# A change to a kernel

A Trainium2 kernel in raw Bass for eight cores. Each change is traced through the code before it is run; then its result is given, and at the end why.

## The inputs

From the reference program:

~~~python
D_MODEL = 1024
BATCH = 1
SEQ = 512
DEPTH = 1
CHUNK = 64
Q_BLOCK = 128
DSA_WIDTH = D_MODEL // 2
DSA_HEAD_DIM = 64
DSA_HEADS = DSA_WIDTH // DSA_HEAD_DIM
IDX_HEADS = 8
IDX_DIM = 64
TOPK_MAX = 256
HG_WIDTH = D_MODEL - DSA_WIDTH
HG_DK = 128
HG_HEADS = HG_WIDTH // HG_DK
HG_DV = HG_WIDTH // HG_HEADS
D_FF = ((8 * D_MODEL // 3 + 255) // 256) * 256
ALPHA = (2.0 * DEPTH) ** 0.25
BETA = (8.0 * DEPTH) ** -0.25
LN_EPS = 1e-5
RMS_EPS = 1e-6
SPLIT_SIZES = (DSA_WIDTH, DSA_WIDTH, DSA_WIDTH, IDX_HEADS * IDX_DIM, IDX_DIM, IDX_HEADS,
               HG_HEADS * HG_DK, HG_HEADS * HG_DK, HG_WIDTH, HG_WIDTH)
D_PROJ = sum(SPLIT_SIZES)
kernel_name = "hybrid_dsa_hgrn2_deepnorm_block"
_drawn_inputs = setup_inputs
def setup_inputs(seed: int = 0) -> dict:
    key = jax.random.key(seed)
    keys = jax.random.split(key, 16)
    f32 = jnp.float32
    x = jax.random.normal(keys[0], (BATCH, SEQ, D_MODEL), f32)
    col_scale = []
    for j, s in enumerate(SPLIT_SIZES):
        col_scale.append(jnp.full((s,), BETA if j in (2, 8) else 1.0, f32))
    col_scale = jnp.concatenate(col_scale)
    w_in = jax.random.normal(keys[1], (DEPTH, D_MODEL, D_PROJ), f32) * (D_MODEL ** -0.5) * col_scale
    w_out = jax.random.normal(keys[2], (DEPTH, D_MODEL, D_MODEL), f32) * (D_MODEL ** -0.5) * BETA
    hg_lb_logits = 0.1 * jax.random.normal(keys[3], (DEPTH + 1, HG_HEADS * HG_DK), f32)
    hg_norm_g = 1.0 + 0.02 * jax.random.normal(keys[4], (DEPTH, HG_WIDTH), f32)
    ln1_g = 1.0 + 0.02 * jax.random.normal(keys[5], (DEPTH, D_MODEL), f32)
    ln1_b = 0.02 * jax.random.normal(keys[6], (DEPTH, D_MODEL), f32)
    w_gate = jax.random.normal(keys[7], (DEPTH, D_MODEL, D_FF), f32) * (D_MODEL ** -0.5) * BETA
    w_up = jax.random.normal(keys[8], (DEPTH, D_MODEL, D_FF), f32) * (D_MODEL ** -0.5) * BETA
    w_down = jax.random.normal(keys[9], (DEPTH, D_FF, D_MODEL), f32) * (D_FF ** -0.5) * BETA
    ln2_g = 1.0 + 0.02 * jax.random.normal(keys[10], (DEPTH, D_MODEL), f32)
    ln2_b = 0.02 * jax.random.normal(keys[11], (DEPTH, D_MODEL), f32)
    return {"x": x, "w_in": w_in, "w_out": w_out, "hg_lb_logits": hg_lb_logits,
            "hg_norm_g": hg_norm_g, "ln1_g": ln1_g, "ln1_b": ln1_b, "w_gate": w_gate,
            "w_up": w_up, "w_down": w_down, "ln2_g": ln2_g, "ln2_b": ln2_b}
def setup_inputs(seed=0):
    import zlib
    import numpy as np
    out = dict(_drawn_inputs(seed))
    spreads = {}
    factors = {'hg_lb_logits': 3.249,
     'hg_norm_g': 8.0,
     'ln1_g': 2.694,
     'ln1_b': 2.732,
     'ln2_g': 2.921,
     'ln2_b': 2.83}
    for name, (base, spread) in spreads.items():
        noise = np.random.default_rng([zlib.crc32(name.encode()), seed]).standard_normal(out[name].shape)
        drawn = base * np.exp(spread * noise) if base else spread * noise
        out[name] = __import__('jax').numpy.asarray(drawn.astype(out[name].dtype))
    for name, factor in factors.items():
        out[name] = (out[name] * factor).astype(out[name].dtype)
    return out
~~~

## The kernel

This version passes the check below. Parts that the changes do not touch are left out, as marked.

~~~python
from contextlib import ExitStack
import concourse.bass as bass
from concourse import mybir
F32 = mybir.dt.float32
F32R = mybir.dt.float32r
I32 = mybir.dt.int32
ALU = mybir.AluOpType
ACT = mybir.ActivationFunctionType
CORES = 8
P = 128
SEQ, D = 512, 1024
OWN = SEQ // CORES
PRIOR = SEQ - OWN
TILES = SEQ // P
KT = D // P
HEADS, DH = 8, 64
PAIRS = HEADS // 2
TOPK = 128
HG = 4
CH = 64
PRIOR_CHUNKS = PRIOR // CH
FF = 2816
FT = FF // P
ALPHA = 2.0 ** 0.25
LN_EPS, RMS_EPS = 1e-5, 1e-6
IDX_SCALE = (64 ** -0.5) * (8 ** -0.5)
NEG = -3.0e38
TAKEN = -3.4e38
FAR = -1.0e30
LEVELS = [32, 16, 8, 4, 2, 1]
NL = len(LEVELS)
assert OWN == CH == DH
CHUNKS = [(c, min(512, FF - c)) for c in range(0, FF, 512)]
IQ, HQ, DQ, HGATE = range(4)
OWN_COLUMNS = ((1536, 2120), (0, 3656))
OUT_TILES = [4, 5, 6, 7, 0, 1, 2, 3]
FFN_TILES = [0, 1, 4, 5, 2, 3, 6, 7]
def ffn_tiles(c):
    return 2 * 512 // CHUNKS[c][1]
SLABS = ([("in", "ik", 2048, 72)]
         + [("own", 0, i) for i in range(KT // 2)]
         + [("in", "dk", 512, 256), ("in", "dk", 768, 256)]
         + [("own", 1, i) for i in range(KT // 2)]
         + [("in", "dv", 0, 256), ("in", "dv", 1, 256), ("x", "y", 0, 256), ("x", "y", 1, 256)]
         + [("value", 3144, 0), ("value", 3144, 1)]
         + [("out", i) for i in range(KT // 2)]
         + [("ffn", c, i) for c in range(len(CHUNKS)) for i in range(KT // ffn_tiles(c))]
         + [("down", q) for q in range(FT // 2)])
NS = len(SLABS)
NDOWN = FT // 2
SPLIT = [n for n, s in enumerate(SLABS) if s[0] in ("in", "x")]
OWN_SLABS = [n for n, s in enumerate(SLABS) if s[0] == "own"]
VALUE0 = SLABS.index(("value", 3144, 0))
OUT0 = SLABS.index(("out", 0))
DOWN0 = SLABS.index(("down", 0))
FFN_SLABS = [[n for n, s in enumerate(SLABS) if s[:2] == ("ffn", c)] for c in range(len(CHUNKS))]
RING = 13
SCRATCH = 1024
DECAYED, SCORED, LOGITS, TURNED = "decayed", "scored", "logits", "turned"
DK1 = SLABS.index(("in", "dk", 768, 256))
USED = [n for n in range(OWN_SLABS[-1] + 1) if n != DK1] + [DK1] + list(range(OWN_SLABS[-1] + 1, NS))
FREED = [(s, None) for s in range(RING)]
# ... lines 63 to 74 left out
PLACES = RING + 9
def slot_of(n):
    return FREED[n][0]
def loaded(n):
    return 16 * sum(1 for m in range(n + 1) if slot_of(m) == slot_of(n))
UNITS = [(k, u, SLABS[n][1]) for k, n in enumerate(SPLIT) for u in range(2 if SLABS[n][3] == 256 else 1)]
OF_KIND = {kind: [j for j, v in enumerate(UNITS) if v[2] == kind] for _, _, kind in UNITS}
NU = len(UNITS)
IK_BANK, IW_BANK = 4, 5
DV_BANK = (1, 2, 3, 0)
Y_BANK = (4, 7, 4, 7)
SUM_BANK = ((5, 1), (5, 6))
FIRST = [(0, 1), (1, 2), (2, 3), (3, 4), (4, 6), (6, 8)]
X_BY_DVE = 4
PIECE_OF = [i for i, (a, b) in enumerate(FIRST) for _ in range(a, b)]
X1T_BANK = (7, 4, 2, 3)
NORM_PIECES = ((0, 128), (128, 256), (256, 512))
AT_BANK = [2 * (h // 4) + h % 2 for h in range(HEADS)]
AT_HALF = [(0, 1, 1, 0)[h % 4] for h in range(HEADS)]
def slab_arrays(w_in, w_out, w_gate, w_up, w_down):
    import numpy as np
    rows = {"in": w_in[0].reshape(KT, P, -1), "out": w_out[0].reshape(KT, P, -1), "gate": w_gate[0].reshape(KT, P, -1),
            "up": w_up[0].reshape(KT, P, -1), "down": w_down[0].reshape(FT, P, -1)}
    made = {"in": [], "ik": [], "out": [], "ffn": [], "down": []}
    def beside(a, b):
        return np.stack([a, b], axis=1).transpose(2, 0, 1, 3).reshape(P, -1)
    for s in SLABS:
        if s[1] == "dv":
            made["in"].append(rows["in"][4 * s[2]:4 * s[2] + 4, :, 1024:1536].transpose(1, 0, 2).reshape(P, -1))
        elif s[0] == "in":
            w = rows["in"][:, :, s[2]:s[2] + s[3]]
            w = w.transpose(1, 0, 2)
            made["ik" if s[1] == "ik" else "in"].append(w.reshape(P, -1))
        elif s[0] == "value":
            made["in"].append(rows["in"][4 * s[2]:4 * s[2] + 4, :, s[1]:s[1] + 512].transpose(1, 0, 2).reshape(P, -1))
        elif s[0] == "own":
            two = rows["in"][2 * s[2]:2 * s[2] + 2]
            made["in"].append(beside(*(two[:, :, c:c + 512] for c in OWN_COLUMNS[s[1]])))
        elif s[0] == "out":
            two = rows["out"][OUT_TILES[2 * s[1]:2 * s[1] + 2]]
            made["out"].append(beside(two[:, :, 0:512], two[:, :, 512:D]))
        elif s[0] == "ffn":
            (c, w), n = CHUNKS[s[1]], ffn_tiles(s[1])
            tiles = FFN_TILES[n * s[2]:n * s[2] + n]
            made["ffn"].append(beside(rows["gate"][tiles][:, :, c:c + w], rows["up"][tiles][:, :, c:c + w]))
        elif s[0] == "down":
            two = rows["down"][2 * s[1]:2 * s[1] + 2]
            made["down"].append(beside(two[:, :, 0:512], two[:, :, 512:D]))
    return {name: np.ascontiguousarray(np.stack(v)) for name, v in made.items()}
def array_of(n):
    def name(m):
        kind = SLABS[m][0]
        return "ik" if SLABS[m][1] == "ik" else "in" if kind in ("own", "value") else kind
    return name(n), sum(1 for m in range(n) if name(m) == name(n))
def build(nc, first, x_own, absent, columns, params, slabs, out):
    with ExitStack() as ctx:
        def sem(name):
            return ctx.enter_context(nc.semaphore(name))
        top = [SCRATCH + 128]
        def at(name, shape, dt, offset):
            return nc.alloc_sbuf_tensor_at(name, shape, dt, offset=offset)
        def keep(name, shape, dt=F32):
            size = 4
            for s in shape[1:]:
                size *= s
            t = at(name, shape, dt, top[0])
            top[0] += (size + 31) // 32 * 32
            assert top[0] <= 229344, (name, top[0])
            return t
        ctx.enter_context(nc.sbuf_tensor("arena", [P, 56500], F32))
# ... lines 145 to 148 left out
        gone = keep("gone", [P, SEQ])
        neg_slope = keep("neg_slope", [P, PAIRS])
        small_t = keep("small_t", [P, 28])
        lb_l = small_t[:, 0:8].rearrange("p (l h) -> p l h", h=HG)
# ... lines 153 to 156 left out
        one_lb = keep("one_lb", [P, HG])
        iw2 = keep("iw2", [P, PAIRS])
        iw_parts = keep("iw_parts", [P, 2, PAIRS])
        top8 = keep("top8", [P, 8])
        nmax = keep("nmax", [P, PAIRS])
        rsum = keep("rsum", [P, PAIRS])
        rinv = keep("rinv", [P, PAIRS])
        chunk_sum = keep("chunk_sum", [P, HG, PRIOR_CHUNKS])
        stats = keep("stats", [P, 2, 4, 6])
# ... lines 166 to 185 left out
        GT = keep("GT", [P, HG, SEQ])
        yT_at = top[0]
        yT = keep("yT", [P, KT, HG * OWN])
        kT_at = top[0]
        kT = keep("kT", [P, PAIRS, SEQ])
        v_at = top[0]
        vN = keep("vN", [P, TILES, 512])
        bm_at = top[0]
        probs = keep("probs", [P, PAIRS, SEQ])
        own_q_at = top[0]
        own_q = keep("own_q", [P, PAIRS, OWN])
        ik2_at = top[0]
        ik2 = keep("ik2", [P, SEQ])
# ... lines 199 to 206 left out
        AT = keep("AT", [P, TILES, HG, OWN])
        AT_lo = at("AT_lo", [P, TILES, HG * OWN], F32R, AT_at)
        AT_hi = at("AT_hi", [P, TILES, HG * OWN], F32R, hq_at)
        o_rms = keep("o_rms", [P, 2])
        hgT = keep("hgT", [P, HG, OWN])
        aT = at("aT", [P, PAIRS, OWN], F32, own_q_at)
        first_raw = at("first_raw", [P, KT, 1024], F32, kk_at)
        hf_raw, x_raw = first_raw[:, :, 0:512], first_raw[:, :, 512:1024]
# ... lines 215 to 220 left out
        E = at("E", [P, NL, HG, OWN], F32, yT_at)
        pT = at("pT", [P, PAIRS, TILES, P], F32, xT_at)
        ik_lo = at("ik_lo", [P, SEQ], F32R, ik2_at)
        ik_hi = at("ik_hi", [P, SEQ], F32R, bm_at + 4096)
        iq_parts = at("iq_parts", [P, PAIRS, 2, OWN], F32R, bm_at + 6144)
        iq_hi = at("iq_hi", [P, PAIRS, OWN], F32R, score_at)
        own_n = at("own_n", [P, 512], F32, bm_at + 2048)
        x1 = at("x1", [P, 512], F32, ik2_at)
# ... lines 229 to 239 left out
        ps = ctx.enter_context(nc.psum_tensor("ps", [P, 8, 512], F32))
# ... lines 241 to 251 left out
        own_copied, own_ps, own_out = sem("own_copied"), sem("own_ps"), sem("own_out")
        iw_ready, iw_summed, ik_ready = sem("iw_ready"), sem("iw_summed"), sem("ik_ready")
        ik_hi_done, ik_lo_done, iq_step = sem("ik_hi_done"), sem("ik_lo_done"), sem("iq_step")
        idx_done, rel_done, acc_done, acc_shifted = (sem(s) for s in ("idx_done", "rel_done", "acc_done", "acc_shifted"))
        topk_step, mask_ready, mask_spread, bias_ready = (
            sem(s) for s in ("topk_step", "mask_ready", "mask_spread", "bias_ready"))
        lb_step, lb_exp = sem("lb_step"), sem("lb_exp")
        f_done, kk_done, ln_done, G_done = sem("f_done"), sem("kk_done"), sem("ln_done"), sem("G_done")
        suffix, own_kept, R_done, R_exp, kd_mul = (sem(s) for s in ("suffix", "own_kept", "R_done", "R_exp", "kd_mul"))
        prior_ps, prior_out = sem("prior_ps"), sem("prior_out")
        lev_sub, lev_exp, lev_mul, lev_ps, A_step = (
            sem(s) for s in ("lev_sub", "lev_exp", "lev_mul", "lev_ps", "A_step"))
        qg_exp, qg_mul = sem("qg_exp"), sem("qg_mul")
        A_hi_done, A_lo_done = sem("A_hi_done"), sem("A_lo_done")
        sq_done, rms_root, rms_done, o_normed, o_turned = (
            sem(s) for s in ("sq_done", "rms_root", "rms_done", "o_normed", "o_turned"))
        ln_root = sem("ln_root")
        hg_scaled, r_step = sem("hg_scaled"), sem("r_step")
        qk_done, masked, exp_done, rinv_done, normed = (
            sem(s) for s in ("qk_done", "masked", "exp_done", "rinv_done", "normed"))
        pT_done, pT_out, pv_done, aT_out = sem("pT_done"), sem("pT_out"), sem("pv_done"), sem("aT_out")
        sums_open, seeded, sum_half, ln_step, ln_norm = (sem(s) for s in ("sums_open", "seeded", "sum_half", "ln_step", "ln_norm"))
        stats_done, stats_spread = sem("stats_done"), sem("stats_spread")
        x1T_ps, x1T_act, x1T_dve, x1_step = sem("x1T_ps"), sem("x1T_act"), sem("x1T_dve"), sem("x1_step")
        silu_done, h_done, hT_out = (sem(s) for s in ("silu_done", "h_done", "hT_out"))
        last_step, stored = sem("last_step"), sem("stored")
        block = ctx.enter_context(nc.Block())
        def raw(n):
            s = slot_of(n)
            return ring[s][:] if s < RING else more[s - RING][:]
        def wait_slab(eng, n):
            eng.wait_ge(slab_loaded[slot_of(n)], loaded(n))
        def wait_used(eng, n):
            if n == SPLIT[0]:
                eng.wait_ge(iw_done, 1)
            elif n in SPLIT:
                eng.wait_ge(unit_done, sum(1 for k, _, _ in UNITS if SPLIT[k] <= n))
            else:
                eng.wait_ge(slab_used, sum(1 for m in range(n + 1) if m not in SPLIT))
        def wait_x_hi(eng, kt):
            if kt < X_BY_DVE:
                eng.wait_ge(x_hi_dve, kt + 1)
            else:
                eng.wait_ge(xT_hi_done, kt + 1 - X_BY_DVE)
        def ik_raw(n):
            return raw(n)[:, 0:KT * 72].rearrange("p (k c) -> p k c", c=72)[:, :, 0:DH]
        def ik_parts(w):
            v = w.rearrange("p (k c) -> p k c", c=P)
            return v[:, :, 0:DH], v[:, :, DH:P]
        def unit_bank(j):
            kind = UNITS[j][2]
            if kind == "ik":
                return IK_BANK
            if kind in ("dv", "y"):
                return {"dv": DV_BANK, "y": Y_BANK}[kind][OF_KIND[kind].index(j)]
            return j % 2
        def level_home(l):
            return 7, 128 * (l // 2)
        def blocks(t, m):
            v = t.rearrange("p h (b t) -> p (h b) t", t=2 * m)
            return v[:, :, 0:m], v[:, :, m:2 * m]
        @block.sync
        def _(sp):
            def load(n):
                before = FREED[n][1]
                if before == DECAYED:
                    sp.wait_ge(kd_mul, 1)
                elif before == SCORED:
                    sp.wait_ge(prior_ps, 1)
                elif before == LOGITS:
                    sp.wait_ge(qk_done, 2)
                elif before == TURNED:
                    sp.wait_ge(pT_done, PAIRS)
                elif before is not None:
                    wait_used(sp, before)
                name, row = array_of(n)
                size = slabs[name].shape[2]
                sp.dma_start(raw(n)[:, 0:size], slabs[name][row]).then_inc(slab_loaded[slot_of(n)], 16)
            for i, (a, b) in enumerate(FIRST):
                rows = first[a * P:b * P, :].rearrange("(p r) c -> p r c", r=b - a)
                sp.dma_start(first_raw[:, a:b, :], rows).then_inc(first_loaded[i], 16)
            sp.dma_start(small_t[:], columns).then_inc(small_loaded, 16)
            own_rows, parameters = ([n for n, f in enumerate(FREED[:NS]) if f[1] == e] for e in (DECAYED, VALUE0 + 1))
            for n in range(OWN_SLABS[KT // 2]):
                load(n)
            sp.dma_start(gone[0:OWN, :], absent.partition_broadcast(OWN).rearrange("p a s -> p (a s)")
                         ).then_inc(gone_loaded, 16)
            for n in range(OWN_SLABS[KT // 2], own_rows[0]):
                load(n)
            sp.wait_ge(idx_done, PAIRS)
            sp.dma_start(x1[:], x_own).then_inc(res_loaded, 16)
            for n in range(own_rows[0], parameters[0]):
                load(n)
            sp.wait_ge(unit_done, OF_KIND["y"][1] + 1)
            sp.dma_start(norms[:].rearrange("p n c -> p (n c)"), params).then_inc(par_loaded, 16)
            for n in range(parameters[0], NS):
                load(n)
            sp.wait_ge(last_step, 3)
            sp.dma_start(out[:, 0:256], x1[:, 0:256]).then_inc(stored, 16)
            sp.wait_ge(stored, 32)
        @block.tensor
        def _(pe):
            mm, turn = nc.tensor.matmul, nc.tensor.transpose
            def three(o, a_hi, a_lo, b_hi, b_lo, first, end):
                mm(o, a_hi, b_hi, start=first, stop=False)
                mm(o, a_hi, b_lo, start=False, stop=False)
                return mm(o, a_lo, b_hi, start=False, stop=end)
            def keep_warm(count):
                for _ in range(count):
                    mm(ps[:, 3, 0:P], ident[:], ident[:], start=True, stop=True)
            def unit(j, tiles=range(KT)):
                k, u, kind = UNITS[j]
                s = slot_of(SPLIT[k])
                pe.wait_ge(lo_done, k + 1)
                if kind == "dk":
                    pe.wait_ge(hf_out, HG)
                if kind == "y" and j < OF_KIND["y"][2]:
                    pe.wait_ge(masked, 1 if j == OF_KIND["y"][0] else PAIRS)
                elif j >= 2:
                    pe.wait_ge(unit_out, j - 1)
                hi, lo = w_hi[:, k % 2, :], ring_lo[s][:]
                if kind == "y":
                    pe.wait_ge(A_lo_done, 1)
                    for part in range(2):
                        for i in range(TILES):
                            c = slice(i * 512 + (2 * u + part) * P, i * 512 + (2 * u + part + 1) * P)
                            last = three(ps[:, unit_bank(j), 256 * part:256 * part + 256], hi[:, c], lo[:, c],
                                         AT_hi[:, i, :], AT_lo[:, i, :], i == 0, i == TILES - 1)
                elif kind == "ik":
                    for kt in range(KT):
                        both = ik_w[:, kt * P:(kt + 1) * P]
                        mm(ps[:, IK_BANK, :], both, xT_hi[:, kt, :], start=kt == 0, stop=False)
                        last = mm(ps[:, IK_BANK, :], both, xT_lo[:, kt, :], start=False, stop=kt == KT - 1)
                else:
                    for kt in tiles:
                        c = slice((2 * kt + u) * P, (2 * kt + u + 1) * P)
                        last = three(ps[:, j % 2, :], hi[:, c], lo[:, c], xT_hi[:, kt, :], xT_lo[:, kt, :],
                                     kt == 0, kt == KT - 1)
                if KT - 1 in tiles:
                    last.then_inc(unit_done, 1)
            def value_products(kts):
                for kt in kts:
# ... lines 394 to 396 left out
                    for i in range(TILES):
                        if kt == 0:
                            if i == 1:
                                pe.wait_ge(own_copied, 2)
                            elif i == 2:
                                pe.wait_ge(own_out, HGATE + 1)
                            else:
                                pe.wait_ge(unit_out, OF_KIND["dk"][2 if i == 0 else 3] + 1)
                        last = three(ps[:, DV_BANK[i], :], xT_hi[:, kt, i * P:(i + 1) * P], xT_lo[:, kt, i * P:(i + 1) * P],
                                     w_hi[:, k % 2, c], ring_lo[slot_of(SPLIT[k])][:, c], kt == 0, kt == KT - 1)
# ... lines 407 to 427 left out
            def index_weights():
                wait_slab(pe, SPLIT[0])
                pe.wait_ge(xo_ready, 1)
                for kt in range(KT):
                    half = kt % 2
                    last = mm(ps[OWN * half:OWN * (half + 1), IW_BANK, 0:8], xo[:, kt, :],
                              raw(SPLIT[0])[:, kt * 72 + DH:kt * 72 + 72], start=kt < 2, stop=kt >= KT - 2)
                last.then_inc(iw_done, 1)
            def beside(o_bank, n, cols, rows, first, end, fresh=()):
                wait_slab(pe, n)
                for kk, stationary in enumerate(rows):
                    if fresh and fresh[kk] % 4 < 2:
                        pe.wait_ge(x1T_act, (0, 1, 4, 5).index(fresh[kk]) + 1)
                    elif fresh:
                        pe.wait_ge(x1T_dve, (2, 3, 6, 7).index(fresh[kk]) + 1)
                    for half in range(2):
                        last = mm(ps[OWN * half:OWN * (half + 1), o_bank, 0:cols], stationary,
                                  raw(n)[:, (2 * kk + half) * cols:(2 * kk + half + 1) * cols],
                                  start=first and kk == 0, stop=end and kk == len(rows) - 1)
                last.then_inc(slab_used, 1)
            def own_products(p, parts=range(KT // 2)):
                pe.wait_ge(xo_ready, 1)
                if p:
                    pe.wait_ge(own_copied, p)
                else:
                    pe.wait_ge(hf_out, HG)
                for i in parts:
                    beside(2, OWN_SLABS[p * KT // 2 + i], 512, [xo[:, kt, :] for kt in (2 * i, 2 * i + 1)],
                           i == 0, i == KT // 2 - 1)
            def own_turned(p):
                pe.wait_ge(own_copied, p + 1)
                if p:
                    pe.wait_ge(own_out, HQ + 1)
                for g in range(4):
                    last = turn(ps[:, 3, g * P:(g + 1) * P], own_n[:, g * P:(g + 1) * P], ident[:])
                last.then_inc(own_ps, 1)
            def four_heads(keys, h0, done):
                for h in range(h0, h0 + 4):
                    a, b = DH * (h % 2), OWN * AT_HALF[h]
                    last = mm(ps[b:b + OWN, 4 + AT_BANK[h], :], own_q[a:a + DH, h // 2, :], keys(a, h // 2),
                              start=True, stop=True)
                last.then_inc(done, 1)
            def index():
                pe.wait_ge(iq_step, 5)
                pe.wait_ge(ik_lo_done, 1)
                pe.wait_ge(iw_ready, 1)
                for g in range(PAIRS):
                    two = iq_parts[:, g, :, :]
                    mm(ps[:, 4 + g, :], two, ik_hi[:], start=True, stop=False)
                    mm(ps[:, 4 + g, :], two, ik_lo[:], start=False, stop=True).then_inc(idx_done, 1)
            def prior_scores():
                pe.wait_ge(kd_mul, 1)
                pe.wait_ge(qg_mul, 1)
                pe.wait_ge(acc_done, PAIRS)
                for i in range(TILES):
                    for h in range(HG):
                        c = 256 * (i % 2) + OWN * h
                        for half in range(min(P, PRIOR - P * i) // OWN):
                            a = P * i + OWN * half
                            last = mm(ps[OWN * half:OWN * (half + 1), 4 + i // 2, c:c + OWN], kkT[:, h, a:a + OWN],
                                      qgT[:, h, :], start=True, stop=True)
                last.then_inc(prior_ps, 1)
            def levels():
# ... lines 491 to 495 left out
                for pair in range(NL // 2):
                    bank, c = level_home(2 * pair)
                    for h in range(HG):
                        for l in (2 * pair, 2 * pair + 1):
                            m, b = LEVELS[l], OWN * (l % 2)
                            X = E[:, l, h, :]
# ... lines 502 to 505 left out
            def values():
                wait_slab(pe, VALUE0)
                wait_slab(pe, VALUE0 + 1)
                pe.wait_ge(masked, PAIRS)
                for g in range(2):
                    for kt in range(KT):
                        if g == 0 and kt % 2 == 0:
                            pe.wait_ge(unit_out, OF_KIND["y"][kt // 2] + 1)
                        for h in (2 * g, 2 * g + 1):
                            b, c = OWN * (h % 2), kt % 4 * 512 + h * P
                            last = mm(ps[b:b + OWN, 6, g * P:(g + 1) * P], yT[:, kt, h * OWN:(h + 1) * OWN],
                                      raw(VALUE0 + kt // 4)[:, c:c + P], start=kt == 0, stop=kt == KT - 1)
                        if g == 1 and kt % 4 == 3:
                            last.then_inc(slab_used, 1)
            def turn_values():
                pe.wait_ge(o_normed, 2)
                for g in range(2):
                    last = turn(ps[:, 6, 256 + g * P:256 + (g + 1) * P], o_n[:, g, :], ident[:])
                last.then_inc(o_turned, 1)
            def logits():
                pe.wait_ge(own_out, DQ + 1)
                pe.wait_ge(unit_out, OF_KIND["dk"][3] + 1)
                pe.wait_ge(prior_out, 1)
                pe.wait_ge(A_step, 1 + NL)
                for h0 in (0, 4):
                    four_heads(lambda a, g: kT[a:a + DH, g, :], h0, qk_done)
            def turn_p(g):
                pe.wait_ge(normed, g + 1)
                if g >= 2:
                    pe.wait_ge(pT_out, g - 1)
                for j in range(TILES):
                    last = turn(ps[:, 2 + g % 2, j * P:(j + 1) * P], probs[:, g, j * P:(j + 1) * P], ident[:])
                last.then_inc(pT_done, 1)
            def weighted_values(g):
                pe.wait_ge(pT_out, 2 * (g // 2) + 2)
                bank = 4 if g < 2 else 7
                pe.wait_ge(masked, 1 if g < 2 else PAIRS)
                pe.wait_ge(unit_out, OF_KIND["dv"][3] + 1)
                for j in range(TILES):
                    for h in (2 * g, 2 * g + 1):
                        b, q = OWN * (h % 2), OWN * AT_HALF[h]
                        last = mm(ps[b:b + OWN, bank, (g % 2) * OWN:(g % 2 + 1) * OWN], vN[:, j, h * DH:(h + 1) * DH],
                                  pT[:, AT_BANK[h], j, q:q + OWN], start=(j == 0), stop=(j == TILES - 1))
                last.then_inc(pv_done, 1)
            def open_sums(s):
                if s:
                    pe.wait_ge(ln_norm, len(NORM_PIECES))
                else:
                    pe.wait_ge(ident_r_ready, 1)
                    pe.wait_ge(masked, PAIRS)
                    pe.wait_ge(unit_out, OF_KIND["y"][2] + 1)
                for part in range(2):
                    one = ident_r[:]
                    mm(ps[:, SUM_BANK[s][part], 0:256].rearrange("p (a b) -> p a b", b=P), one,
                       one.unsqueeze(1).broadcast_to([P, 2, P]), start=True, stop=False).then_inc(sums_open, 1)
            def sums(s, n, rows, end):
                wait_slab(pe, n)
                for part in range(2):
                    for kk, stationary in enumerate(rows):
                        for half in range(2):
                            a = (2 * kk + half) * 512 + 256 * part
                            last = mm(ps[OWN * half:OWN * (half + 1), SUM_BANK[s][part], 0:256], stationary, raw(n)[:, a:a + 256],
                                      start=False, stop=end and kk == len(rows) - 1)
                    if end and part == 0:
                        last.then_inc(sum_half, 1)
                last.then_inc(slab_used, 1)
            def mix(i):
                if i == 0:
                    pe.wait_ge(seeded, 1)
                    pe.wait_ge(masked, PAIRS)
                    pe.wait_ge(r_step, 1)
                if i >= 2:
                    pe.wait_ge(aT_out, i - 1)
                sums(0, OUT0 + i, [(hgT if i < 2 else aT)[:, kt % 4, :] for kt in OUT_TILES[2 * i:2 * i + 2]], i == KT // 2 - 1)
            pe.wait_ge(ident_ready, 1)
            keep_warm(11)
            dk, y = (OF_KIND[kind] for kind in ("dk", "y"))
            first_units()
            unit(OF_KIND["ik"][0])
            index_weights()
            own_products(0)
            unit(dk[0])
            own_turned(0)
            unit(dk[1])
            index()
            own_products(1)
            unit(dk[2])
            own_turned(1)
            unit(dk[3])
            value_products((0, 1))
            prior_scores()
            levels()
            value_products((2, 3))
            logits()
            value_products((4, 5, 6, 7))
            for i in range(4):
                unit(y[i])
            pe.wait_ge(unit_out, OF_KIND["dv"][2] + 1)
            turn_p(0)
            turn_p(1)
            open_sums(0)
            values()
            turn_p(2)
            turn_p(3)
            weighted_values(0)
            weighted_values(1)
            turn_values()
            weighted_values(2)
            weighted_values(3)
            mix(0)
            mix(1)
            mix(2)
            mix(3)
            keep_warm(7)
            for k in range(4):
                pe.wait_ge(ln_norm, min(k, 2) + 1)
                turn(ps[:, X1T_BANK[k], 0:P], x1n[:, k * P:(k + 1) * P], ident[:]).then_inc(x1T_ps, 1)
            def ffn(c):
                if c >= 2:
                    pe.wait_ge(h_done, c - 1)
                n, slabs_of = ffn_tiles(c), FFN_SLABS[c]
                for i, m in enumerate(slabs_of):
                    tiles = FFN_TILES[n * i:n * i + n]
                    beside(c % 2, m, CHUNKS[c][1], [x1T[:, kt, :] for kt in tiles], i == 0, i == len(slabs_of) - 1,
                           tiles if c == 0 else ())
            for c in range(len(CHUNKS)):
                ffn(c)
                if c == 0:
                    open_sums(1)
            for q in range(NDOWN):
                if q == 0:
                    pe.wait_ge(seeded, 2)
                pe.wait_ge(hT_out, 8 * ((2 * q + 1) // 4 + 1))
                sums(1, DOWN0 + q, [hT[:, f, :] for f in (2 * q, 2 * q + 1)], q == NDOWN - 1)
        @block.scalar
        def _(act):
            def cp(o, i, scale=1.0):
                return nc.scalar.activation(o, i, ACT.Copy, scale=scale)
            def split_hi(k):
                n = SPLIT[k]
                wait_slab(act, n)
                if k >= 3:
                    wait_used(act, SPLIT[k - 2])
                elif k:
                    act.wait_ge(hf_done, HG)
                if SLABS[n][1] == "ik":
                    ins = cp(ik_parts(ik_w[:])[0], ik_raw(n))
                else:
                    ins = cp(w_hi[:, k % 2, :], raw(n))
                ins.then_inc(hi_done, 1)
# ... lines 656 to 663 left out
            def out_of(j):
                k, u, kind = UNITS[j]
                g = OF_KIND[kind].index(j)
                if kind == "dv" and g < TILES - 1:
                    act.wait_ge(dv_done, g + 1)
                else:
                    act.wait_ge(unit_done, j + 1)
                src = ps[:, unit_bank(j), :]
                if kind == "ik":
                    cp(ik2[0:OWN, :], src[0:OWN, :])
                    cp(half_sum[0:OWN, :], src[OWN:P, :]).then_inc(unit_out, 1)
                elif kind == "dk":
                    cp(kT[:, g, :], src).then_inc(unit_out, 1)
                elif kind == "dv":
                    if g == 0:
                        act.wait_ge(mask_ready, 1)
                    cp(vN[:, g, :], src).then_inc(unit_out, 1)
                else:
                    cp(yT[:, 2 * g:2 * g + 2, :], src.rearrange("p (i f) -> p i f", i=2)).then_inc(unit_out, 1)
            def own_copy(p):
                wait_used(act, OWN_SLABS[(p + 1) * KT // 2 - 1])
                if p:
                    act.wait_ge(own_ps, p)
                cp(own_n[:], ps[:, 2, :]).then_inc(own_copied, 1)
            def turned_of(which):
                return ps[:, 3, :].rearrange("p (g k q) -> p g k q", k=2, q=OWN)[:, :, which % 2, :]
            def to_heads(p, scale):
                act.wait_ge(own_ps, p // 2 + 1)
                if p == DQ:
                    act.wait_ge(idx_done, PAIRS)
                cp(own_q[:], turned_of(p), scale).then_inc(own_out, 1)
            def load_table(function):
                nc.scalar.activation(warm[:], eps_ln[:], function)
            def seed():
                act.wait_ge(sums_open, 4)
                act.wait_ge(x1_step, 2)
                for part in range(2):
                    last = cp(ps[:, SUM_BANK[1][part], 0:256], x1[:, 256 * part:256 * (part + 1)], ALPHA)
                last.then_inc(seeded, 1)
            def exps(g):
                act.wait_ge(masked, g + 1)
                nc.scalar.activation(probs[:, g, :], probs[:, g, :], ACT.Exp, bias=nmax[:, g:g + 1], scale=-1.0,
                                     accum_out=rsum[:, g:g + 1]).then_inc(exp_done, 1)
            def turned_p(g):
                act.wait_ge(pT_done, g + 1)
                cp(pT[:, g, :, :].rearrange("p j q -> p (j q)"), ps[:, 2 + g % 2, :]).then_inc(pT_out, 1)
            dk, dv, y = (OF_KIND[kind] for kind in ("dk", "dv", "y"))
            for h in range(HG):
                act.wait_ge(hf_done, h + 1)
                nc.scalar.activation(kkT[:, h, :], ps[:, h, :], ACT.Sigmoid).then_inc(hf_out, 1)
            out_of(OF_KIND["ik"][0])
            act.wait_ge(iw_done, 1)
            for half in range(2):
                for odd in range(2):
                    last = cp(iw_parts[OWN * half:OWN * (half + 1), odd, :],
                              ps[OWN * odd:OWN * (odd + 1), IW_BANK, half:8:2], IDX_SCALE)
            last.then_inc(iw_ready, 1)
            split_hi(1)
            act.wait_ge(ik_ready, 2)
            cp(ik_hi[:], ik2[:]).then_inc(ik_hi_done, 1)
            for h in range(HG):
                act.wait_ge(kk_done, h + 1)
                nc.scalar.activation(GT[:, h, :], GT[:, h, :], ACT.Ln).then_inc(ln_done, 1)
            own_copy(0)
            out_of(dk[0])
# ... lines 729 to 731 left out
            out_of(dk[1])
            for g in range(PAIRS):
                act.wait_ge(idx_done, g + 1)
                if g >= 2:
                    act.wait_ge(acc_done, g - 1)
                nc.scalar.activation(rel[:, g % 2, :], ps[:, 4 + g, :], ACT.Relu).then_inc(rel_done, 1)
            act.wait_ge(acc_done, PAIRS)
            cp(half_sum[0:OWN, :], acc[OWN:P, :]).then_inc(acc_shifted, 1)
            split_hi(3)
# ... lines 741 to 748 left out
            to_heads(DQ, DH ** -0.5)
            nc.scalar.activation(hgT[:], turned_of(HGATE), ACT.Silu).then_inc(own_out, 1)
            out_of(dk[3])
            split_hi(4)
            act.wait_ge(prior_ps, 1)
            cp(AT[:, 0:2, :, :].rearrange("p i h t -> p (i h t)"), ps[:, 4, :])
            cp(AT[:, 2, :, :].rearrange("p h t -> p (h t)"), ps[:, 5, 0:256])
            cp(AT[0:OWN, 3, :, :].rearrange("p h t -> p (h t)"), ps[0:OWN, 5, 256:512]).then_inc(prior_out, 1)
            act.wait_ge(prior_out, 1)
            act.wait_ge(A_step, 1 + NL)
            cp(AT_hi[:], AT[:].rearrange("p i h t -> p i (h t)")).then_inc(A_hi_done, 1)
            split_hi(5)
            act.wait_ge(mask_ready, 2)
            cp(gone[OWN:P, :], gone[0:OWN, :]).then_inc(mask_spread, 1)
            exps(0)
            exps(1)
            exps(2)
            exps(3)
            split_hi(6)
            for i in range(TILES):
                out_of(dv[i])
            out_of(y[0])
            load_table(ACT.Sqrt)
            for i in range(1, 4):
                out_of(y[i])
            turned_p(0)
            turned_p(1)
            wait_used(act, VALUE0 + 1)
            for g in range(2):
                last = nc.scalar.activation(o_sq[:, g, :], ps[:, 6, g * P:(g + 1) * P], ACT.Square,
                                            accum_out=o_rms[:, g:g + 1])
            last.then_inc(sq_done, 1)
            act.wait_ge(sq_done, 1)
            nc.scalar.activation(o_rms[:], o_rms[:], ACT.Sqrt, scale=1.0 / P, bias=eps_rms[:, 0:1]).then_inc(rms_root, 1)
            turned_p(2)
            turned_p(3)
            for part in range(2):
                act.wait_ge(pv_done, 2 * part + 2)
                cp(aT[:, 2 * part:2 * part + 2, :].rearrange("p g q -> p (g q)"), ps[:, (4, 7)[part], 0:128]
                   ).then_inc(aT_out, 1)
            def root(s):
                act.wait_ge(ln_step, 2 * s + 1)
                nc.scalar.activation(rstd[:, s:s + 1], moments[:, s, 1:2], ACT.Sqrt, bias=eps_ln[:, 0:1]
                                     ).then_inc(ln_root, 1)
            def spread_stats(s):
                act.wait_ge(stats_done, 2 * s + 2)
                cp(stats[0:OWN, s, 2:4, :], stats[OWN:P, s, 0:2, :]).then_inc(stats_spread, 1)
            spread_stats(0)
            root(0)
            for kt in (0, 1, 4, 5):
                k = kt % 4
                act.wait_ge(x1T_ps, k + 1)
                nc.scalar.activation(x1T[:, kt, :], ps[:, X1T_BANK[k], OWN * (kt // 4):OWN * (kt // 4 + 1)], ACT.Identity,
                                     scale=g1_t[:, kt:kt + 1], bias=b1_t[:, kt:kt + 1]).then_inc(x1T_act, 1)
            load_table(ACT.Silu)
            def silu(c):
                w = CHUNKS[c][1]
                wait_used(act, FFN_SLABS[c][-1])
                if c >= 2:
                    act.wait_ge(h_done, c - 1)
                nc.scalar.activation(silu_n[OWN:P, c % 2, 0:w], ps[0:OWN, c % 2, 0:w], ACT.Silu).then_inc(silu_done, 1)
# ... lines 810 to 819 left out
        def _(dve):
            V = nc.vector
            def split_lo(k):
                n = SPLIT[k]
                dve.wait_ge(hi_done, k + 1)
                if SLABS[n][1] == "ik":
                    hi, lo = ik_parts(ik_w[:])
                    V.tensor_tensor(lo, ik_raw(n), hi.bitcast(F32), ALU.subtract).then_inc(lo_done, 1)
                    return
                V.tensor_tensor(ring_lo[slot_of(n)][:], raw(n), w_hi[:, k % 2, :].bitcast(F32), ALU.subtract
                                ).then_inc(lo_done, 1)
# ... lines 831 to 877 left out
            for t, c in enumerate(reversed(range(PRIOR_CHUNKS))):
                if t == 0:
                    ins = V.tensor_copy(chunk_sum[:, :, c], G4[:, :, c, CH - 1])
                else:
                    dve.wait_ge(suffix, t)
                    ins = V.tensor_tensor(chunk_sum[:, :, c], chunk_sum[:, :, c + 1], G4[:, :, c, CH - 1], ALU.add)
# ... lines 884 to 888 left out
            for odd in range(2):
                rows = slice(OWN * odd, OWN * (odd + 1))
                V.tensor_copy(iq_parts[0:OWN, :, odd, :], iq_hi[rows, :, :]).then_inc(iq_step, 1)
                V.tensor_tensor(iq_parts[OWN:P, :, odd, :], own_q[rows, :, :], iq_hi[rows, :, :].bitcast(F32), ALU.subtract
                                ).then_inc(iq_step, 1)
            split_lo(2)
            dve.wait_ge(iw_ready, 1)
            V.tensor_tensor(iw2[:], iw_parts[:, 0, :], iw_parts[:, 1, :], ALU.add).then_inc(iw_summed, 1)
            dve.wait_ge(iw_summed, 1)
            for g in range(PAIRS):
                dve.wait_ge(rel_done, g + 1)
                if g == 0:
                    ins = V.tensor_scalar(acc[:], rel[:, 0, :], iw2[:, 0:1], None, ALU.mult)
                else:
                    dve.wait_ge(acc_done, g)
                    ins = V.scalar_tensor_tensor(out=acc[:], in0=rel[:, g % 2, :], scalar=iw2[:, g:g + 1], in1=acc[:],
# ... lines 905 to 915 left out
            def spread_levels():
# ... lines 917 to 920 left out
                for l, m in enumerate(LEVELS):
                    bank, c = level_home(l)
                    rows = slice(OWN * (l % 2), OWN * (l % 2) + OWN)
                    dve.wait_ge(A_step, l + 1)
                    dst = AT[OWN:P, TILES - 1, :, :].rearrange("p h (b t) -> p h b t", t=2 * m)[:, :, :, m:2 * m]
                    msk = level_mask[OWN:P, l, :].rearrange("p (b t) -> p b t", t=m).unsqueeze(1
                          ).broadcast_to([OWN, HG, CH // (2 * m), m])
                    src = ps[rows, bank, c:c + 128].rearrange("p (h b t) -> p h b t", h=HG, t=m)
                    V.copy_predicated(out=dst, mask=msk, data=src).then_inc(A_step, 1)
            def low_scores():
                dve.wait_ge(A_hi_done, 1)
                V.tensor_tensor(AT_lo[:], AT[:].rearrange("p i h t -> p i (h t)"), AT_hi[:].bitcast(F32), ALU.subtract
                                ).then_inc(A_lo_done, 1)
            taken = [0]
            def select_keys(count):
                for t in range(taken[0], min(taken[0] + count, TOPK // 4)):
                    dve.wait_ge(topk_step, t + 2)
                    if t % 2 == 0:
                        V.max(out=top8[0:OWN, :], in_=score[0:OWN, :]).then_inc(topk_step, 1)
                    else:
                        V.match_replace(out=score[0:OWN, :], in_to_replace=top8[0:OWN, :], in_values=score[0:OWN, :],
                                        imm_value=TAKEN).then_inc(topk_step, 1)
                taken[0] += count
# ... lines 944 to 953 left out
            V.tensor_scalar(score[0:OWN, :], score[0:OWN, :], TAKEN, FAR, ALU.not_equal, ALU.mult).then_inc(bias_ready, 1)
            dve.wait_ge(bias_ready, 1)
            V.tensor_tensor(gone[0:OWN, :], score[0:OWN, :], gone[0:OWN, :], ALU.add).then_inc(mask_ready, 1)
            split_lo(5)
            dve.wait_ge(mask_spread, 1)
            for g in range(PAIRS):
                V.scalar_tensor_tensor(out=probs[:, g, :], in0=dist[:], scalar=neg_slope[:, g:g + 1], in1=gone[:],
                                       op0=ALU.mult, op1=ALU.add).then_inc(bias_ready, 1)
            for g in range(PAIRS):
                dve.wait_ge(qk_done, g // 2 + 1)
                dve.wait_ge(bias_ready, 2 + g)
                V.tensor_tensor_reduce(out=probs[:, g, :], in0=ps[:, 4 + g, :], in1=probs[:, g, :], scale=-1.0,
                                       scalar=3.0e38, op0=ALU.add, op1=ALU.min, accum_out=nmax[:, g:g + 1]
                                       ).then_inc(masked, 1)
            for g in range(PAIRS):
                dve.wait_ge(exp_done, g + 1)
                V.reciprocal(rinv[:, g:g + 1], rsum[:, g:g + 1]).then_inc(rinv_done, 1)
                dve.wait_ge(rinv_done, g + 1)
                V.tensor_scalar(probs[:, g, :], probs[:, g, :], rinv[:, g:g + 1], None, ALU.mult).then_inc(normed, 1)
            split_lo(6)
            dve.wait_ge(sums_open, 2)
            dve.wait_ge(res_loaded, 16)
            for part in range(2):
                ins = V.tensor_scalar(ps[:, SUM_BANK[0][part], 0:256], x1[:, 256 * part:256 * (part + 1)], ALPHA, None, ALU.mult)
            ins.then_inc(seeded, 1)
            dve.wait_ge(rms_root, 1)
            V.reciprocal(o_rms[:], o_rms[:]).then_inc(rms_done, 1)
            dve.wait_ge(rms_done, 1)
            for g in range(2):
                V.tensor_scalar(o_n[:, g, :], ps[:, 6, g * P:(g + 1) * P], o_rms[:, g:g + 1], None, ALU.mult
                                ).then_inc(o_normed, 1)
            dve.wait_ge(o_turned, 1)
            dve.wait_ge(hg_scaled, HG)
            V.tensor_tensor(hgT[:].rearrange("p h t -> p (h t)"), ps[:, 6, 256:512],
                            hgT[:].rearrange("p h t -> p (h t)"), ALU.mult).then_inc(r_step, 1)
            def moments_of(s):
                for half in range(2):
                    if half:
                        wait_used(dve, (OUT0 + KT // 2, NS)[s] - 1)
                    else:
                        dve.wait_ge(sum_half, s + 1)
                    V.bn_stats(out=stats[:, s, half, :], in_=ps[:, SUM_BANK[s][half], 0:256]).then_inc(stats_done, 1)
                dve.wait_ge(stats_done, 2 * s + 2)
                V.tensor_copy(stats[OWN:P, s, 2:4, :], stats[0:OWN, s, 0:2, :]).then_inc(stats_spread, 1)
                dve.wait_ge(stats_spread, 2 * s + 2)
                V.bn_aggr(out=moments[:, s, :], in_=stats[:, s, :, :]).then_inc(ln_step, 1)
            def scale_of(s):
                dve.wait_ge(ln_root, s + 1)
                V.reciprocal(rstd[:, s:s + 1], rstd[:, s:s + 1]).then_inc(ln_step, 1)
                dve.wait_ge(ln_step, 2 * s + 2)
# ... lines 1004 to 1029 left out
            def centred(half):
                cols = slice(256 * half, 256 * (half + 1))
                V.scalar_tensor_tensor(out=x1[:, cols], in0=ps[:, SUM_BANK[1][half], 0:256], scalar=moments[:, 1, 0:1],
                                       in1=g2[:, cols], op0=ALU.subtract, op1=ALU.mult).then_inc(last_step, 1)
# ... lines 1034 to 1042 left out
        def _(pool):
            g = nc.gpsimd
            n = [0]
            def then(ins):
                n[0] += 1
                ins.then_inc(const_step, 1)
                pool.wait_ge(const_step, n[0])
# ... lines 1050 to 1106 left out
            for h in range(HG):
                g.tensor_scalar(hgT[:, h, :], hgT[:, h, :], norm_g[:, h:h + 1], None, ALU.mult).then_inc(hg_scaled, 1)
            pool.wait_ge(par_loaded, 16)
            pool.wait_ge(ln_norm, len(NORM_PIECES))
# ... lines 1111 to 1113 left out
def kernel(x, w_in, w_out, hg_lb_logits, hg_norm_g, ln1_g, ln1_b, w_gate, w_up, w_down, ln2_g, ln2_b):
# ... lines 1115 to 1137 left out
    given = {k: nc.dram_tensor(k, v.shape, mybir.dt.from_np(v.dtype), kind="ExternalInput").ap()
             for k, v in cores[0].items()}
    out = nc.dram_tensor("out_y", (P, 512), F32, kind="ExternalOutput").ap()
# ... lines 1141 to 1145 left out
~~~

## The check

Each version is built for the chip and then run in the instruction-level simulator with its race detector on. The run must end, and the outputs must be finite and agree with the reference within bounds. A version can fail by a data race, a semaphore race, a deadlock, NaN or inf, wrong values, a read of memory that it has not written, or a refusal by the build. The simulator fills memory that was never written with NaN and refuses most reads of bytes that still belong to an earlier tile. The race detector takes semaphore waits and drains, with what follows from them, as order. Queue order serves between TensorE's matmuls and transposes, except in the row-tile case below; on another engine it does not order a compute instruction's write after an earlier compute instruction's read, whatever the distance. It also counts as data races, when nothing orders them, two engines on one PSUM bank and 32-partition quadrant, reads included; two matmuls from different row tiles of one tiling mode into one bank and quadrant; and two Pool instructions in which different Q7 cores both read or both write the same 16 partitions, the cores being counted from each operand's start partition. A wait on an engine's compute instruction covers its earlier compute instructions. Most reads of SBUF or PSUM bytes last written under another tensor's name are refused, padding included.

## Change 1, to the kernel above

~~~diff
--- before.py
+++ after.py
@@ -33,7 +33,7 @@
 CHUNKS = [(c, min(512, FF - c)) for c in range(0, FF, 512)]
 IQ, HQ, DQ, HGATE = range(4)
 OWN_COLUMNS = ((1536, 2120), (0, 3656))
-OUT_TILES = [4, 5, 6, 7, 0, 1, 2, 3]
+OUT_TILES = [0, 1, 2, 3, 4, 5, 6, 7]
 FFN_TILES = [0, 1, 4, 5, 2, 3, 6, 7]
 def ffn_tiles(c):
     return 2 * 512 // CHUNKS[c][1]
@@ -269,7 +269,7 @@
         hg_scaled, r_step = sem("hg_scaled"), sem("r_step")
         qk_done, masked, exp_done, rinv_done, normed = (
             sem(s) for s in ("qk_done", "masked", "exp_done", "rinv_done", "normed"))
-        pT_done, pT_out, pv_done, aT_out = sem("pT_done"), sem("pT_out"), sem("pv_done"), sem("aT_out")
+        pT_done, pT_dve, pT_out, pv_done, aT_out = sem("pT_done"), sem("pT_dve"), sem("pT_out"), sem("pv_done"), sem("aT_out")
         sums_open, seeded, sum_half, ln_step, ln_norm = (sem(s) for s in ("sums_open", "seeded", "sum_half", "ln_step", "ln_norm"))
         stats_done, stats_spread = sem("stats_done"), sem("stats_spread")
         x1T_ps, x1T_act, x1T_dve, x1_step = sem("x1T_ps"), sem("x1T_act"), sem("x1T_dve"), sem("x1_step")
@@ -321,7 +321,8 @@
                 elif before == LOGITS:
                     sp.wait_ge(qk_done, 2)
                 elif before == TURNED:
-                    sp.wait_ge(pT_done, PAIRS)
+                    sp.wait_ge(pT_done, 2)
+                    sp.wait_ge(pT_dve, 32)
                 elif before is not None:
                     wait_used(sp, before)
                 name, row = array_of(n)
@@ -531,13 +532,14 @@
                     four_heads(lambda a, g: kT[a:a + DH, g, :], h0, qk_done)
             def turn_p(g):
                 pe.wait_ge(normed, g + 1)
-                if g >= 2:
-                    pe.wait_ge(pT_out, g - 1)
                 for j in range(TILES):
                     last = turn(ps[:, 2 + g % 2, j * P:(j + 1) * P], probs[:, g, j * P:(j + 1) * P], ident[:])
                 last.then_inc(pT_done, 1)
             def weighted_values(g):
-                pe.wait_ge(pT_out, 2 * (g // 2) + 2)
+                if g < 2:
+                    pe.wait_ge(pT_dve, 16 * (g + 1))
+                else:
+                    pe.wait_ge(pT_out, g - 1)
                 bank = 4 if g < 2 else 7
                 pe.wait_ge(masked, 1 if g < 2 else PAIRS)
                 pe.wait_ge(unit_out, OF_KIND["dv"][3] + 1)
@@ -573,10 +575,11 @@
                 if i == 0:
                     pe.wait_ge(seeded, 1)
                     pe.wait_ge(masked, PAIRS)
+                if i < 2:
+                    pe.wait_ge(aT_out, i + 1)
+                else:
                     pe.wait_ge(r_step, 1)
-                if i >= 2:
-                    pe.wait_ge(aT_out, i - 1)
-                sums(0, OUT0 + i, [(hgT if i < 2 else aT)[:, kt % 4, :] for kt in OUT_TILES[2 * i:2 * i + 2]], i == KT // 2 - 1)
+                sums(0, OUT0 + i, [(aT if i < 2 else hgT)[:, kt % 4, :] for kt in OUT_TILES[2 * i:2 * i + 2]], i == KT // 2 - 1)
             pe.wait_ge(ident_ready, 1)
             keep_warm(11)
             dk, y = (OF_KIND[kind] for kind in ("dk", "y"))
@@ -601,18 +604,16 @@
             for i in range(4):
                 unit(y[i])
             pe.wait_ge(unit_out, OF_KIND["dv"][2] + 1)
-            turn_p(0)
-            turn_p(1)
+            turn_p(2)
+            turn_p(3)
             open_sums(0)
             values()
-            turn_p(2)
-            turn_p(3)
             weighted_values(0)
             weighted_values(1)
-            turn_values()
             weighted_values(2)
             weighted_values(3)
             mix(0)
+            turn_values()
             mix(1)
             mix(2)
             mix(3)
@@ -705,7 +706,7 @@
                 nc.scalar.activation(probs[:, g, :], probs[:, g, :], ACT.Exp, bias=nmax[:, g:g + 1], scale=-1.0,
                                      accum_out=rsum[:, g:g + 1]).then_inc(exp_done, 1)
             def turned_p(g):
-                act.wait_ge(pT_done, g + 1)
+                act.wait_ge(pT_done, g - 1)
                 cp(pT[:, g, :, :].rearrange("p j q -> p (j q)"), ps[:, 2 + g % 2, :]).then_inc(pT_out, 1)
             dk, dv, y = (OF_KIND[kind] for kind in ("dk", "dv", "y"))
             for h in range(HG):
@@ -771,8 +772,8 @@
             load_table(ACT.Sqrt)
             for i in range(1, 4):
                 out_of(y[i])
-            turned_p(0)
-            turned_p(1)
+            turned_p(2)
+            turned_p(3)
             wait_used(act, VALUE0 + 1)
             for g in range(2):
                 last = nc.scalar.activation(o_sq[:, g, :], ps[:, 6, g * P:(g + 1) * P], ACT.Square,
@@ -780,8 +781,6 @@
             last.then_inc(sq_done, 1)
             act.wait_ge(sq_done, 1)
             nc.scalar.activation(o_rms[:], o_rms[:], ACT.Sqrt, scale=1.0 / P, bias=eps_rms[:, 0:1]).then_inc(rms_root, 1)
-            turned_p(2)
-            turned_p(3)
             for part in range(2):
                 act.wait_ge(pv_done, 2 * part + 2)
                 cp(aT[:, 2 * part:2 * part + 2, :].rearrange("p g q -> p (g q)"), ps[:, (4, 7)[part], 0:128]
@@ -971,6 +970,12 @@
                 dve.wait_ge(rinv_done, g + 1)
                 V.tensor_scalar(probs[:, g, :], probs[:, g, :], rinv[:, g:g + 1], None, ALU.mult).then_inc(normed, 1)
             split_lo(6)
+            for g in range(2):
+                dve.wait_ge(normed, g + 1)
+                for h in range(4):
+                    rows = probs[32 * h:32 * (h + 1), g, :].rearrange("p (j q r) -> p q j r", q=4, r=32)
+                    for q in range(4):
+                        V.transpose(pT[32 * q:32 * (q + 1), g, :, 32 * h:32 * (h + 1)], rows[:, q, :, :]).then_inc(pT_dve, 1)
             dve.wait_ge(sums_open, 2)
             dve.wait_ge(res_loaded, 16)
             for part in range(2):
~~~

### Trace

1. The diff, in order.
- `OUT_TILES` becomes the identity, which sets the packing of the "out" slabs and the stationaries in `mix`.
- A semaphore `pT_dve` is added.
- The TURNED load waits for `pT_done` 2 and `pT_dve` 32 instead of `pT_done` 4.
- `turn_p` loses its `pT_out` wait.
- `weighted_values(g)` waits for `pT_dve` 16·(g+1) when g<2, and otherwise for `pT_out` g-1.
- `mix` takes aT first and hgT later, with its waits swapped.
- The PE order becomes turn_p(2), turn_p(3), open_sums(0), values, weighted_values(0..3), mix(0), turn_values, mix(1..3).
- ACT's `turned_p` waits for `pT_done` g-1. Only g=2,3 are called, before the squares.
- DVE gains 32 `V.transpose` instructions from probs to pT for g=0,1, after `split_lo(6)`.

2. `OUT_TILES`. Do the slabs and stationaries still agree? `slab_arrays` packs w_out rows by `OUT_TILES[2*i:2*i+2]`, and `mix(i)` indexes by the same list. mix(0) covers tiles 0,1 with aT[0], aT[1]. mix(1) covers 2,3 with aT[2], aT[3]. mix(2) and mix(3) cover 4 to 7 with hgT[0..3]. Previously tiles 4..7 came first with hgT, so the pairing of tile and operand is unchanged.

3. Values of the transposes. `rows` is probs[32h:32h+32, g, :] split as (j q r) with r=32. Fixing q gives [32, 4, 32] at columns 128j+32q+r. The output is pT[32q:32q+32, g, j, 32h:32h+32]. Blockwise, out[r, j, c] = probs[32h+c, g, 128j+32q+r]. PE's transpose gives pT[p, g, j, c'] = probs[c', g, 128j+p]; with p=32q+r and c'=32h+c these match. First trip (g=0, h=0, q=0) writes partitions 0..31, columns 0..31. A middle trip (g=0, h=2, q=1) reads partitions 64..95 and writes partitions 32..63, columns 64..95. The last (g=1, h=3, q=3) fills the final corner. The Trainium skill's VectorE page says that the DVE transposes 32×32 blocks and cannot span them, and each operand here is 32 partitions with runs of 32. Both are in SBUF with one input each. It gives no dtype limit for this path.

4. Count of `pT_dve`: 2·4·4 = 32 increments, all from DVE. Thresholds 16 and 32 mark the end of g=0 and g=1, and the TURNED wait of 32 is reachable. `normed` reaches 4 in the earlier loop, so the added waits for 1 and 2 pass and cover the writes of probs[:, g, :].

5. pT lies at `xT_at`. Can DVE overwrite xT while PE still reads it for dv? DVE reaches the transposes after `split_lo(6)`, which waits for `hi_done` 7. ACT's `split_hi(6)` first does `wait_used(act, SPLIT[4])`, that is `unit_done` 1+4+4 = 9, the end of the dv units. The dv products are the last printed readers of xT_hi and xT_lo. The y units read AT_hi and AT_lo. That ordering holds, apart from the partly unseen `value_products`.

6. TURNED slot. probs is 4·512·4 = 8192 bytes, one slab. Its late readers are the turns of g=2,3 (`pT_done` 2) and the DVE transposes (`pT_dve` 32), and both are awaited. The FREED lines are left out, so which slot carries TURNED is not checked further.

7. PSUM for the turns. turn_p(2) uses bank 2 and turn_p(3) uses bank 3, each once, so the removed `pT_out` wait has no reuse to guard. The wait on `unit_out` dv[2]+1 covers ACT's reads of banks 2 and 3 (DV_BANK 1→2, 2→3). ACT's thresholds are `pT_done` 1 and 2, which fit.

8. weighted_values banks. Bank 4 held y[0], y[2] and bank 7 held y[1], y[3]. The old `pT_out` wait on ACT is gone for g<2; is ACT still done reading? `values()` waits at kt=6 for `unit_out` y[3]+1 before weighted_values is issued, so yes. The `masked` waits are kept.

9. weighted_values operands. Which pT rows does each g read? The stationary loop is `for h in (2 * g, 2 * g + 1)` and the moving operand is `pT[:, AT_BANK[h], j, q:q + OWN]`. `AT_BANK = [2 * (h // 4) + h % 2 ...]` gives 0,1,0,1,2,3,2,3. So:
- g=0 reads pT[0] for h=0 and pT[1] for h=1.
- g=1 reads pT[0] and pT[1].
- g=2 reads pT[2] for h=4 and pT[3] for h=5.
- g=3 reads pT[2] and pT[3].
The old wait, `2 * (g // 2) + 2`, gave 2,2,4,4, matching those pairs of rows.

10. The new waits against step 9. For g=0 PE waits for `pT_dve` 16, which covers only transposes into pT[:, 0]. The h=1 matmul, j=0, reads pT[:, 1, 0, 64:128] (AT_HALF[1]=1). The writers are the g=1 transposes with h=2 and h=3, increments 25 to 32. Does another wait cover them? Before this point PE waits for `normed` 3 and 4 (incremented ahead of the transposes), `sums_open` comes from PE itself, `values()` waits on slabs, `masked` and `unit_out`, and `unit_out` comes from ACT, which at y waits for nothing later on DVE than `split_lo(6)` and the y products. The value slabs' loads might carry some hidden wait, since FREED is unseen. Even a TURNED wait with `pT_dve` 32 there could hide the g=0 case, so g=2 is tested too.

11. For g=2 PE waits for `pT_out` 1, which is turned_p(2), while h=5 reads pT[:, 3, j, 64:128], written by ACT's turned_p(3), increment 2. turned_p(3) follows all of `unit_out`, so no `unit_out` wait covers it. `aT_out` and `r_step` waits come later. The TURNED condition names `pT_done` and `pT_dve`, not `pT_out`, so no printed slab wait covers this copy either. This read is unordered with its writer.

12. Progress. DVE's transposes need only earlier work, then `sums_open` 2 comes from PE after turn_p(3), which needs `normed` 4. ACT's squares need values, then `pv_done` 2 and 4, which PE issues before mix(0). mix(0) needs `seeded` 1 and `aT_out` 1. turn_values needs `o_normed` 2, after `rms_root`, which ACT issues before aT. mix(2) needs `r_step` 1, after `o_turned`. No cycle appears. turn_values between mix(0) and mix(1) writes bank 6, while the open sums are in banks 5 and 1, so the accumulation bits are untouched.

13. Weighing. Transpose values, xT overlay, banks, slab packing and progress close. The waits in weighted_values treat g as a pT row, whereas the rows are picked by `AT_BANK[h]`; g=0 and g=2 each read a row whose writer is not awaited. The g=0 case is met first: an SBUF race between DVE's write of pT[:, 1] and PE's read. Stale values could follow, but the race detector should report the missing order. The forecast is a data race.

Verdict before the run: it fails with a data race (chance of passing: 4 in 100).

### Result

The version failed with a data race.

~~~text
RaceCondition: Single-core race (core 0)
READ(pT_130) without proper synchronization with prior op WRITE(pT_130) which is DVE instruction #158, but this READ is only synchronized with DVE instructions through #149.
Prior Instruction I-1780 : DVE StreamTranspose out=[dt.float32@pT_130_set+576:[[2048, 32], [128, 4], [1, 32]]] in=[dt.float32@probs_108_set+131584:[[2048, 32], [128, 4], [1, 32]]]  update:S[pT_dve]++1
[cut]
~~~

## Trying a fix

Step 10 found it: DVE #158, at pT offset 576 = 512 + 64, is the `pT[:, 1]` transpose for h=2, q=0, increment 25; the `pT_dve` 16 wait reaches only #149. Step 11 names the same slip for `pT_out`. Both pairs need full counts: 32 and 2.

~~~diff
--- before.py
+++ after.py
@@ -538,7 +538,7 @@
             def weighted_values(g):
                 if g < 2:
-                    pe.wait_ge(pT_dve, 16 * (g + 1))
+                    pe.wait_ge(pT_dve, 32)
                 else:
-                    pe.wait_ge(pT_out, g - 1)
+                    pe.wait_ge(pT_out, 2)
                 bank = 4 if g < 2 else 7
                 pe.wait_ge(masked, 1 if g < 2 else PAIRS)
~~~

Each pair of heads now waits for both rows of `pT` that `AT_BANK` selects. Both counts are reachable: DVE makes 32 transposes before it waits for `sums_open`, and ACT makes both copies before it waits for `pv_done`. The `pT_out` wait also orders the later reuse of banks 2 and 3. What remains is a fault hidden in left-out lines, such as an overlay or a slab slot; the printed orders close, so passing is likely. Chance of passing: 88 in 100.

The patched version passed the check.

The pass confirms that counts of 32 and 2 close the reported race and that nothing else fails in the simulator; the patched version was not run on a chip. One run tested both waits together, so the `pT_out` hunk is not proven alone. The patch cures the fault. It gives up the start of g=0 after row 0 alone and that of g=2 after row 2 alone, which their h=1 and h=5 matmuls could not use, and keeps the rest of the change.

## Why change 1 failed

The detector's rule on order decides: a read on one engine needs a wait that reaches the last writer of its bytes on another. `weighted_values(g)` picks its pT rows by `AT_BANK[h]`, not by g, so each g needs both rows of its pair. Before the change, `pe.wait_ge(pT_out, 2 * (g // 2) + 2)` covered them.

The architecture page of the Trainium skill says engines synchronize only through semaphores, so a chip whose DVE lags could read old bytes there. Not run.

The trace in hindsight. Steps 9 and 10 decided it, and both hold: the first listed the rows each g reads, the second set the wait against the increments of row 1.

Step 10 left open that a slab wait, with the FREED lines unprinted, might hide the g=0 case. The message settles that no wait did. Step 11's second fault, `pT_out` 1 while h=5 reads row 3, is real by the code, though the printed message does not show it. The patched version waits for `pT_out` 2 and lacks it. Steps 5 and 6 rested partly on left-out lines, and the pass of the patched version shows no fault there in the simulator.

To carry over. When one wait for a whole group of copies is split into a wait per group, list through the index table (here `AT_BANK[h]`) which rows each consumer reads, and check that, for every one of them, this wait or another one ahead of the read covers the last writer.
